# A change to a kernel

A Trainium2 kernel in raw Bass. Each change is traced through the code before it is run; then its result is given, and at the end why.

## The inputs

From the reference program:

~~~python
D_MODEL = 1024
BATCH = 1
SEQ = 256
DEPTH = 2
N_MIXERS = 2
N_ATTN_LAYERS = (DEPTH + 1) // 2
N_MLSTM_LAYERS = DEPTH // 2
DA_HEADS = 8
DA_HEAD_DIM = 64
DA_V_DIM = 2 * DA_HEAD_DIM
DA_PROJ = 3 * DA_HEADS * 2 * DA_HEAD_DIM
Q_BLOCK = 128
REL_BUCKETS = 32
REL_MAX_DIST = 128
ML_HEADS = 4
ML_V_DIM = D_MODEL // ML_HEADS
ML_QK_DIM = ML_V_DIM // 2
ML_CHUNK = 64
CONV_WIDTH = 4
ML_QK_WIDTH = 2 * ML_HEADS * ML_QK_DIM
ML_V_WIDTH = ML_HEADS * ML_V_DIM
ML_PROJ = ML_QK_WIDTH + 2 * ML_V_WIDTH + 2 * ML_HEADS
D_FF = 4 * D_MODEL
EPS = 1e-6
DEPTH_2 = 1
PLE_DIM = 256
RET_HEADS = 4
RET_QK_DIM = 256
RET_V_DIM = 512
RET_CHUNK = 128
MLA_HEADS = 8
MLA_NOPE_DIM = 128
MLA_ROPE_DIM = 64
MLA_QK_DIM = MLA_NOPE_DIM + MLA_ROPE_DIM
MLA_V_DIM = 128
MLA_Q_LORA = 384
MLA_KV_LORA = 256
ATTN_BLOCK = 128
D_FF_2 = 4 * D_MODEL
ROPE_BASE = 10000.0
RMS_EPS = 1e-6
RET_QK_W = RET_HEADS * RET_QK_DIM
RET_V_W = RET_HEADS * RET_V_DIM
MLA_V_W = MLA_HEADS * MLA_V_DIM
def setup_inputs(seed=0):
    out = dict(first_inputs(seed))
    for name, value in second_inputs(seed + 1).items():
        if name != "x":
            out[name + "_2"] = value
    return out
def setup_inputs(seed=0):
    import zlib
    import numpy as np
    out = dict(_drawn_inputs(seed))
    spreads = {}
    factors = {'mlstm_b_i': 64.0,
     'mlstm_conv_b': 8.0,
     'mlstm_head_norm': 2.814,
     'ret_norm_2': 10.796,
     'q_lat_norm_2': 8.0,
     'kv_lat_norm_2': 4.75,
     'q_norm_2': 8.0,
     'k_norm_2': 8.0,
     'norm_ple_2': 146.935,
     'norm_mlp_2': 3.539}
    for name, (base, spread) in spreads.items():
        noise = np.random.default_rng([zlib.crc32(name.encode()), seed]).standard_normal(out[name].shape)
        drawn = base * np.exp(spread * noise) if base else spread * noise
        out[name] = __import__('jax').numpy.asarray(drawn.astype(out[name].dtype))
    for name, factor in factors.items():
        out[name] = (out[name] * factor).astype(out[name].dtype)
    return out
~~~

## The kernel

This version passes the check below. Parts that the changes do not touch are left out, as marked.

~~~python
import math
from contextlib import ExitStack
import numpy as np
import concourse.bass as bass
from concourse import mybir
F32 = mybir.dt.float32
F32R = mybir.dt.float32r
BF16 = mybir.dt.bfloat16
I32 = mybir.dt.int32
ALU = mybir.AluOpType
ACT = mybir.ActivationFunctionType
AXIS = mybir.AxisListType.X
P = 128
S = 256
TT = S // P
D = 1024
DC = D // P
FF = 4 * D
HALF = 512
# ... lines 20 to 22 left out
RING = 8
AHEAD = 6
AHEAD_0 = AHEAD - 1
DA_H, DA_D = 8, 64
# ... lines 27 to 29 left out
MLA_H, NOPE, ROPE = 8, 128, 64
MLA_QK = NOPE + ROPE
Q_LORA, KV_LORA = 384, 256
# ... lines 33 to 36 left out
SCORE = 3 * P
# ... lines 38 to 40 left out
GAIN = {}
# ... lines 42 to 72 left out
def schedule(w):
    groups, stream = {}, []
    count = [0]
    def group(name, weight, col, ncols, source, nchunks, act, dve, rows=0, per=2, last=None):
# ... lines 77 to 91 left out
    def mlp(which, w1, w2):
        stream.append(("mlp", count[0], w1, w2, which))
        mlps.append(count[0])
        count[0] += 2 * 4 * (FF // HALF)
# ... lines 96 to 119 left out
    at = np.cumsum([0, D, D, 2 * D, 2 * D, Q_LORA, KV_LORA + ROPE, D, D]).tolist()
# ... lines 121 to 148 left out
    mlp(2, w["w_up_2"], w["w_down_2"])
    assert groups["ao1"]["index"] % 2 and groups["mw1"]["index"] % 2 and groups["wo1"]["index"] % 2
    for n in range(2):
        group(f"pl{n}", w["w_ple_2"], n * HALF, HALF, "pT", 2, 2, 0)
# ... lines 153 to 156 left out
    for g in groups.values():
        act, dve = act + g["act"], dve + g["dve"]
        g["act_end"], g["dve_end"] = act, dve
        by_index.append(g)
    return groups, by_index, stream, mlps
def turns():
# ... lines 163 to 167 left out
    pairs = [2] * (DC // 2)
    split("x0", pairs)
    order.append(("gains", 1, 0))
    for name in ("q0", "k0", "q1", "k1"):
# ... lines 172 to 178 left out
    split("x1", pairs)
    split("x2", pairs)
# ... lines 181 to 184 left out
    split("yT", pairs)
    split("x3", pairs)
    split("x5", pairs)
# ... lines 188 to 198 left out
    split("roT", pairs + pairs)
    split("moT", pairs)
    split("mixT", pairs)
    split("x6", pairs)
    split("pT", [2])
    split("x7", pairs)
    table, act, dve = {}, 0, 0
    for i, (name, a, d) in enumerate(order):
        table[name] = dict(index=i, act=act, dve=dve, act_end=act + a, dve_end=dve + d)
# ... lines 208 to 210 left out
def turn_of(source, c):
    if source == "latq":
        name = "lat"
    elif source == "latkv":
        name, c = "lat", c + Q_LORA // P
    else:
        name = source
    return f"{name}.{c // 2 * 2}", c % 2
def build(nc, w, out):
    groups, group_list, stream, mlps = schedule(w)
    turn, turn_list = turns()
    total_units = stream[-1][1] + 1
    NX = 8
    with ExitStack() as ctx:
        def sb(name, shape, dt=F32, scope=ctx):
            return scope.enter_context(nc.sbuf_tensor(name, [P, *shape], dt))
        def sem(name):
            return ctx.enter_context(nc.semaphore(name))
        x = sb("x", [TT, D])
        with ExitStack() as ph:
# ... lines 231 to 238 stand in the diff
        gains = sb("gains", [P])
        trig = sb("trig", [2, TT, NINV])
        zeros = sb("zeros", [HALF], BF16)
        mhalf = sb("mhalf", [2 * DA_H])
        ssx = sb("ssx", [NX, TT])
        msx = sb("msx", [NX, TT])
# ... lines 245 to 250 left out
        with ExitStack() as ph:
# ... lines 252 to 254 left out
            da_v = sb("da_v", [TT, D], scope=ph)
# ... lines 256 to 259 left out
            da_o = sb("da_o", [TT, D], scope=ph)
# ... lines 261 to 279 left out
            pos_f = sb("pos_f", [TT], scope=ph)
            inv = sb("inv", [NINV], scope=ph)
            fgain_t = sb("fgain_t", [DC], scope=ph)
        with ExitStack() as ph:
            sb("below_angles", [2 * TT * HALF + 2 * DA_H * S + TT * D + DA_H * SCORE + 4 * SCORE + DA_H * SCORE
                                + 2 * SCORE], scope=ph)
# ... lines 286 to 293 stand in the diff
            p_sb = sb("p_sb", [TT, 2 * P], scope=ph)
            p_hi = sb("p_hi", [2, S], F32R, scope=ph)
            p_lo = sb("p_lo", [2, S], F32R, scope=ph)
            ple = sb("ple", [TT, D], scope=ph)
            gate = sb("gate", [TT, D], scope=ph)
            gained = gate
        with ExitStack() as ph:
            ml_qk = sb("ml_qk", [2, TT, HALF], scope=ph)
            ml_t = sb("ml_t", [2 * ML_H, S], scope=ph)
            ml_v = sb("ml_v", [TT, ML_H, ML_V + 1], scope=ph)
            ml_o = sb("ml_o", [TT, D], scope=ph)
            ml_n = sb("ml_n", [TT, ML_H, ML_V + 1], scope=ph)
            ml_w = sb("ml_w", [ML_H, SCORE], scope=ph)
# ... lines 307 to 318 left out
        ph = ctx
# ... lines 320 to 345 left out
        lo_sb = flat_q[:, 0:TT * D].rearrange("p (t n) -> p t n", t=TT)
# ... lines 347 to 365 left out
        with ExitStack() as ph:
            gm = sb("gm", [TT, D], scope=ph)
            gr = sb("gr", [TT, D], scope=ph)
            b_hi = sb("b_hi", [2 * DC, S], F32R, scope=ph)
            b_lo = sb("b_lo", [2 * DC, S], F32R, scope=ph)
        pair = [ctx.enter_context(nc.psum_tensor(f"pair{i}", [P, TT, HALF], F32)) for i in range(2)]
# ... lines 372 to 377 stand in the diff
        unit_used = sem("unit_used")
        group_act = sem("group_act")
        group_dve = sem("group_dve")
        turn_filled = sem("turn_filled")
        turn_act = sem("turn_act")
        turn_dve = sem("turn_dve")
# ... lines 384 to 409 left out
        trig_ready = sem("trig_ready")
        da_scored = sem("da_scored")
        da_biased = sem("da_biased")
        da_maxed = sem("da_maxed")
        da_exped = sem("da_exped")
# ... lines 415 to 423 stand in the diff
        down_half = sem("down_half")
        fgain_loaded = sem("fgain_loaded")
        ml_loaded = sem("ml_loaded")
        ml_abs = sem("ml_abs")
        ml_ln = sem("ml_ln")
# ... lines 429 to 466 left out
        bias_dram = nc.dram_tensor("bias_scratch", (DA_H, SCORE), F32, kind="Internal").ap()
        bias_rep = nc.dram_tensor("bias_replicas", (P, DA_H, SCORE), F32, kind="Internal").ap()
        def own_order(eng, step):
            count = [0]
            def mark(ins):
                ins.then_inc(step, 1)
                count[0] += 1
                return count[0]
            def wait(n=None):
                eng.wait_ge(step, count[0] if n is None else n)
# ... lines 477 to 484 left out
        def wait_group(eng, name):
            eng.wait_ge(unit_used, groups[name]["units"][-1][0] + 1)
        def group_ps(name):
            return pair[groups[name]["index"] % 2]
        def turn_bank(name):
            return turn_ps[:, turn[name]["index"] % 2, :]
        def wait_turn(eng, name):
            eng.wait_ge(turn_filled, turn[name]["index"] + 1)
        OPERAND = {"x0": (a_hi, a_lo, 0), "x2": (a_hi, a_lo, 0), "x5": (a_hi, a_lo, 0), "x7": (a_hi, a_lo, 0),
                   "oT": (o_hi, o_lo, 0), "yT": (y_hi, y_lo, 0), "latq": (lat_hi, lat_lo, 0),
                   "latkv": (lat_hi, lat_lo, Q_LORA // P), "roT": (b_hi, b_lo, 0), "moT": (a_hi, a_lo, 0),
                   "mixT": (b_hi, b_lo, 0), "pT": (p_hi, p_lo, 0)}
        SPLIT = {"x0": (a_hi, a_lo, "attn_norm", 0), "x1": (a_hi, a_lo, "mlp_norm", 0),
                 "x2": (a_hi, a_lo, "mlstm_norm", 0), "x3": (a_hi, a_lo, "mlp_norm", DC),
                 "x5": (a_hi, a_lo, "norm_mix_2", 0), "x6": (a_hi, a_lo, "norm_mlp_2", 0),
                 "x7": (a_hi, a_lo, "norm_ple_2", 0), "oT": (o_hi, o_lo, "attn_subln", None),
                 "yT": (y_hi, y_lo, "mlstm_head_norm", 0),
                 "lat": (lat_hi, lat_lo, "q_lat_norm_2", 0), "roT": (b_hi, b_lo, "ret_norm_2", 0),
                 "moT": (a_hi, a_lo, None, 0), "mixT": (b_hi, b_lo, None, 0), "pT": (p_hi, p_lo, None, 0)}
        def split_parts(name):
            base, c0 = name.split(".")
            hi, lo, g, at = SPLIT[base]
            c0 = int(c0)
            n = turn[name]["act_end"] - turn[name]["act"]
            for j in range(n):
                c = c0 + j
                scale = None if g is None else gain(g, 0 if at is None else at + c)
                yield turn_bank(name)[:, j * S:(j + 1) * S], hi[:, c, :], lo[:, c, :], scale
        def run_group(name, each, slots=None, part=slice(None)):
# ... lines 514 to 524 left out
        def _(sp):
# ... lines 526 to 529 left out
            def load(k, src, chunks, ncols, it=None):
                if it is not None or k >= RING:
                    used = k - RING + 1
                    sp.wait_ge(unit_used, used if it is None else it * RING + used)
                dst = raw[:, k % RING, 0:chunks * ncols].rearrange("p (c n) -> p c n", n=ncols)
                sp.dma_start(dst, src).then_inc(landed[k % RING], 16)
            def load_up(w1, k, i, it=None):
                cols = slice(i * HALF, (i + 1) * HALF) if it is None else bass.ds(it * HALF, HALF)
                rows = w1.rearrange("(c p) n -> p c n", p=P)
                for u in range(4):
                    load(k + u, rows[:, 2 * u:2 * u + 2, cols], 2, HALF, it)
            def load_down(w2, k, i, it=None):
                for u in range(4):
                    at = i * HALF + u * P if it is None else it * HALF + (u * P - HALF)
                    src = w2[at:at + P, :] if it is None else w2[bass.ds(at, P), :]
                    load(k + u, src.rearrange("p (c n) -> p c n", c=1), 1, D, it)
            def load_small():
                for name, rows in GAIN_ROWS[1:]:
                    at = GAIN[name]
                    sp.dma_start(gain_rows[at:at + rows, :], gain_source(name)).then_inc(gains_loaded, 16)
                sp.dma_start(square[:, 1:, :], w["c_square"][:, 1:, :]).then_inc(squares_loaded, 16)
            for item in stream:
                if item[0] == "unit":
                    _, k, src, chunks, ncols = item
                    load(k, src, chunks, ncols)
                    if k == RING - 1:
# ... lines 556 to 563 left out
            for n in range(2):
                for tt in range(TT):
                    sp.wait_ge(out_ready, 2 * n + tt + 1)
                    sp.dma_start(out[0, tt * P:(tt + 1) * P, n * HALF:(n + 1) * HALF],
                                 gate[:, tt, n * HALF:(n + 1) * HALF]).then_inc(out_stored, 16)
            sp.wait_ge(out_stored, 64)
        @block.tensor
        def _(pe):
            seen = {"source": 0}
            next_turn = [0]
            def product(o, hi, lo, whi, wlo, start, stop):
                pe.matmul(o, hi, whi, start=start, stop=False)
                pe.matmul(o, hi, wlo, start=False, stop=False)
                return pe.matmul(o, lo, whi, start=False, stop=stop)
            def wait_source(source, c):
                name, j = turn_of(source, c)
                value = turn[name]["dve"] + j + 1
                if value > seen["source"]:
                    pe.wait_ge(turn_dve, value)
                    seen["source"] = value
            def open_turn(name):
                assert turn[name]["index"] == next_turn[0], name
                next_turn[0] += 1
                if turn[name]["index"] >= 2:
                    before = turn_list[turn[name]["index"] - 2]
                    if before["act_end"] > before["act"]:
                        pe.wait_ge(turn_act, before["act_end"])
                    if before["dve_end"] > before["dve"]:
                        pe.wait_ge(turn_dve, before["dve_end"])
                return turn_bank(name)
            def transposed(name, sources):
                bank = open_turn(name)
                for j, src in enumerate(sources):
                    last = pe.transpose(bank[:, j * P:(j + 1) * P], src, ident)
# ... lines 598 to 600 left out
            def x_turn(v, c):
                if v == 0:
                    pe.wait_ge(x_loaded[c // 4], 16)
                elif v == 5:
                    pe.wait_ge(x_ready, x_version(4, 2 if c < 4 else 4))
                else:
                    pe.wait_ge(x_ready, x_version(v, 2 if c < 4 else 4))
                transposed(f"x{v}.{c}", chunks_of(x, c, 2))
            def open_pair(name):
                i = groups[name]["index"]
                if i >= 2:
# ... lines 612 to 614 left out
                    if before["dve"]:
                        pe.wait_ge(group_dve, before["dve_end"])
                return group_ps(name)
            def dense(name, slots=None, part=slice(None)):
                g = groups[name]
                ps = group_ps(name) if part.start else open_pair(name)
                hi, lo, c_at = OPERAND[g["source"]]
                ncols, last_c = g["ncols"], g["units"][-1][1] + g["units"][-1][2] - 1
                def unit(u):
                    k, c0, n = u
                    wait_source(g["source"], c0 + n - 1)
                    pe.wait_ge(lo_ready, k + 1)
                    for tt in range(TT):
                        for j in range(n):
                            c = c0 + j
                            cols = slice(j * ncols, (j + 1) * ncols)
                            rows = slice(tt * P, (tt + 1) * P)
                            last = product(ps[:, tt, 0:ncols], hi[:, c_at + c, rows], lo[:, c_at + c, rows],
# ... lines 633 to 696 stand in the diff
                                    last.then_inc(unit_used, 1)
                            if n == 0 and tt == 1:
                                last.then_inc(down_half, 1)
                            if n == 1 and tt == 0:
                                last_slot()
                def down_step(k, h, it=None):
                    pe.wait_ge(hid_lo, at(h + TT, it, TT))
                    for u in range(4):
                        pe.wait_ge(lo_ready, at(k + u + 1, it, RING))
                        for tt in range(TT):
                            rows = slice(tt * P, (tt + 1) * P)
                            for n in range(2):
                                cols = slice(n * HALF, (n + 1) * HALF)
                                slot = (k + u) % RING
                                last = product(down[n][:, tt, :], h_hi[:, u, rows], h_lo[:, u, rows],
                                               w_hi[:, slot, cols], w_lo[:, slot, cols], False, False)
                        last.then_inc(unit_used, 1)
                up_first(k0)
# ... lines 715 to 725 stand in the diff
            bank = open_turn("gains0")
            pe.transpose(bank[:, 0:DC], gain_rows[0:DC, :], ident[0:DC, 0:DC]).then_inc(turn_filled, 1)
            def setup_slot():
                pe.wait_ge(squares_loaded, 16)
                pe.wait_ge(gains_loaded, 16 * (len(GAIN_ROWS) - 1))
                transposed("gains", [gain_rows[:, :]])
# ... lines 732 to 735 left out
            x_turn(0, 0)
            x_turn(0, 2)
            x_turn(0, 4)
            def qk_turns(name, n):
                pe.wait_ge(group_act, groups[name]["act_end"])
                for half in range(2):
                    cols = [qk_sb[:, n, tt, (2 * half + j) * P:(2 * half + j + 1) * P]
                            for j in range(2) for tt in range(TT)]
                    transposed(f"{name}{'ab'[half]}", cols)
            def da_score(h):
# ... lines 746 to 749 left out
                pe.wait_ge(turn_act, turn["k0b" if h < 4 else "k1b"]["act_end"])
                for m in range(2):
                    rows = slice(DA_D * m, DA_D * (m + 1))
                    pe.matmul(score[:, m, WIDE], da_q[rows, h, P:S], da_k[rows, h, :], start=True, stop=True)
                    last = pe.matmul(score[:, m, TALL], da_q[rows, h, 0:P], da_k[rows, h, 0:P], start=True, stop=True)
# ... lines 755 to 758 left out
            def da_value(h):
                bank = open_turn(f"av{h}")
                pe.wait_ge(turn_act, turn[f"ap{h}"]["act_end"])
# ... lines 762 to 770 left out
            dense("q0", {0: lambda: x_turn(0, 6), 2: setup_slot})
            dense("k0")
            qk_turns("q0", 0)
            dense("q1", {1: lambda: qk_turns("k0", 1), 2: lambda: da_score(0), 3: lambda: da_score(1)})
# ... lines 775 to 785 left out
            ao_units(dense, [lambda: values(4), lambda: (probs(6), da_out_turn(4)), lambda: values(6),
                             lambda: da_out_turn(6), None, None, lambda: (x_turn(1, 0), x_turn(1, 2)), None])
            first, second = slice(0, 2), slice(2, 4)
            mlp(0, "x1", {0: lambda: (x_turn(1, 4), x_turn(1, 6))},
                lambda: (x_turn(2, 0), x_turn(2, 2)))
# ... lines 791 to 850 left out
            def ret_score(h):
                if h >= 2:
                    pe.wait_ge(ret_decayed, h - 1)
                pe.wait_ge(turn_dve, turn["rk1b"]["dve_end"])
# ... lines 855 to 878 left out
            def mla_score(h):
# ... lines 880 to 883 left out
                pe.wait_ge(turn_act, turn["mkn3"]["act_end"])
                pe.wait_ge(turn_dve, turn["mkr1"]["dve_end"])
                rows = slice(ROPE * (h % 2), ROPE * (h % 2 + 1))
                for cols, q, k in ((WIDE, slice(P, S), slice(0, S)), (TALL, slice(0, P), slice(0, P))):
                    o = score[:, h % 2, cols]
                    pe.matmul(o, lq_n[:, h, q], lk_n[:, h, k], start=True, stop=False)
                    last = pe.matmul(o, lq_t[rows, h // 2, q], lk_t[rows, h // 2, k], start=False, stop=True)
# ... lines 891 to 894 left out
            def mla_value(h):
                bank = open_turn(f"lv{h}")
                pe.wait_ge(turn_act, turn[f"lp{h}"]["act_end"])
# ... lines 898 to 908 left out
            dense("cq", {1: lambda: (x_turn(5, 4), x_turn(5, 6))}, first)
# ... lines 910 to 948 left out
            def mo_turn(c):
                pe.wait_ge(turn_act, turn["lv7"]["act_end"])
# ... lines 951 to 957 left out
            dense("bm1", {2: lambda: mix_turn(0), 3: lambda: mix_turn(2)})
            dense("wo0", {1: lambda: (mix_turn(4), mix_turn(6))}, first)
            dense("wo1", None, slice(0, 1))
            dense("wo0", None, second)
            dense("wo1", {2: lambda: (x_turn(6, 0), x_turn(6, 2))}, slice(1, 4))
# ... lines 963 to 970 stand in the diff
            dense("pg0", {0: lambda: (x_turn(7, 4), x_turn(7, 6))})
            dense("pg1")
        @block.scalar
        def _(act):
            mark, own = own_order(act, act_step)
# ... lines 976 to 983 left out
            def split_unit(k, it=None):
                if it is not None or k >= RING:
                    used = k - RING + 1
                    act.wait_ge(unit_used, used if it is None else it * RING + used)
                land = 16 * (k // RING + 1)
                act.wait_ge(landed[k % RING], land if it is None else it * 16 + land)
                n = sizes.get(k, UNIT) if it is None else UNIT
                act.activation(w_hi[:, k % RING, 0:n], raw[:, k % RING, 0:n], ACT.Copy).then_inc(hi_ready, 1)
            def split_until(k):
                while split_to[0] <= min(k, total_units - 1):
                    split_unit(split_to[0])
                    split_to[0] += 1
            def split_turn(name):
                wait_turn(act, name)
                for src, hi, _, scale in split_parts(name):
                    if scale is None:
                        act.activation(hi, src, ACT.Copy).then_inc(turn_act, 1)
                    else:
                        act.activation(hi, src, ACT.Copy, scale=scale).then_inc(turn_act, 1)
            first, second = slice(0, 2), slice(2, 4)
            def x_squares(v):
                if v == 0:
                    for half in x_loaded:
                        act.wait_ge(half, 16)
# ... lines 1008 to 1011 left out
                for tt in range(TT):
                    square_sum((gained if v == 5 else x)[:, tt, :], ssx[:, v, tt:tt + 1], slice(0, D), x_squared,
                               TT * (v - (v > 4)) + tt + 1)
            def dense(name, slots=None, part=slice(None), ahead=AHEAD):
                run_group(name, lambda u: split_until(u[0] + ahead), slots, part)
            def empty(name, outs, func=ACT.Copy, scales=None):
                wait_group(act, name)
                for tt in range(TT):
                    ps = group_ps(name)[:, tt, 0:groups[name]["ncols"]]
                    ps = ps if len(outs[tt].shape) == 2 else ps.rearrange("p (a b) -> p a b", a=outs[tt].shape[1])
                    if scales is None:
                        act.activation(outs[tt], ps, func).then_inc(group_act, 1)
                    else:
                        act.activation(outs[tt], ps, func, scale=scales[tt]).then_inc(group_act, 1)
            def row_norm(v):
                return [rstd[:, v, tt:tt + 1] for tt in range(TT)]
            def mlp(m, meanwhile=None):
                k0, steps = mlps[m], FF // HALF
                h0 = m * steps * TT
# ... lines 1031 to 1055 stand in the diff
                    step_tail(k0 - 4, i)
                step(k0 + 4 + RING * (steps - 2), h0 + TT * (steps - 1))
                split_to[0] = k0 + 8 * steps
            act.dma_start(gain_rows[0:DC, :], gain_source(GAIN_ROWS[0][0])).then_inc(gains0_loaded, 16)
            act.dma_start(square[:, 0, :], w["c_square"][:, 0, :]).then_inc(const_loaded, 16)
            wait_turn(act, "gains0")
            act.activation(gains[:, 0:DC], turn_bank("gains0")[:, 0:DC], ACT.Copy).then_inc(turn_act, 1)
            act.wait_ge(turn_act, 1)
            split_turn("x0.0")
            split_until(0)
            split_turn("x0.2")
            split_until(1)
            def setup_slot():
                wait_turn(act, "gains")
                act.activation(gains[:, DC:], turn_bank("gains")[:, DC:P], ACT.Copy).then_inc(turn_act, 1)
                act.wait_ge(turn_act, turn["gains"]["act_end"])
# ... lines 1072 to 1085 left out
            def da_probs(h):
                wait_turn(act, f"ap{h}")
                act.activation(da_pt[:, h % 2, :], turn_bank(f"ap{h}")[:, 0:SCORE], ACT.Copy).then_inc(turn_act, 1)
            def da_value(h):
                wait_turn(act, f"av{h}")
                for tt in range(TT):
                    square_sum(turn_bank(f"av{h}")[:, tt * P:(tt + 1) * P], da_ss[:, h // 2, tt, h % 2:h % 2 + 1],
                               slice(0, P), turn_act, turn[f"av{h}"]["act"] + tt + 1)
            empty_qk = lambda name, n: empty(name, [qk_sb[:, n, tt, :] for tt in range(TT)], scales=row_norm(0))
            def copy_heads(name, dst, h0):
                for half in range(2):
                    turn_name = f"{name}{'ab'[half]}"
                    wait_turn(act, turn_name)
                    act.activation(dst[:, h0 + 2 * half:h0 + 2 * half + 2, :],
                                   turn_bank(turn_name).rearrange("p (h s) -> p h s", h=2), ACT.Copy)\
# ... lines 1101 to 1105 left out
            dense("k0")
            empty_qk("k0", 1)
            copy_heads("q0", da_q, 0)
            dense("q1", {1: lambda: copy_heads("k0", da_k, 0), 3: lambda: da_exp(0)})
# ... lines 1110 to 1126 left out
            empty("v1", [da_v[:, tt, HALF:D] for tt in range(TT)], scales=row_norm(0))
# ... lines 1128 to 1133 left out
            mlp(0)
# ... lines 1135 to 1139 left out
            dense("gate")
            act.wait_ge(rstd_ready, 3)
            empty("gate", [gate_in[:, tt, :] for tt in range(TT)], scales=row_norm(2))
# ... lines 1143 to 1163 left out
            def silu(b):
                act.wait_ge(turn_dve, turn[f"conv{b}"]["dve_end"])
                two = ml_t[:, 2 * b:2 * b + 2, :]
                act.activation(two, two, ACT.Silu).then_inc(ml_silu, 1)
            def ml_square(h):
                for tt in range(TT):
                    name = f"mv{h}.{tt}"
                    wait_turn(act, name)
                    act.activation(ml_n[:, tt, h, :], turn_bank(name)[:, 0:ML_V + 1], ACT.Copy).then_inc(turn_act, 1)
# ... lines 1173 to 1237 left out
            def mla_probs(h):
                wait_turn(act, f"lp{h}")
                act.activation(l_pt[:, h % 2, :], turn_bank(f"lp{h}")[:, 0:SCORE], ACT.Copy).then_inc(turn_act, 1)
            def mla_value(h):
                wait_turn(act, f"lv{h}")
                act.wait_ge(l_reced, h + 1)
                for tt in range(TT):
                    act.activation(lo_sb[:, tt, h * P:(h + 1) * P], turn_bank(f"lv{h}")[:, tt * P:(tt + 1) * P],
                                   ACT.Copy, scale=l_rec[:, h % 2, 1 - tt:2 - tt]).then_inc(turn_act, 1)
# ... lines 1247 to 1307 left out
            empty("gm1", [gm[:, tt, HALF:D] for tt in range(TT)], ACT.Sigmoid, row_norm(5))
# ... lines 1309 to 1311 left out
            empty("gr1", [gr[:, tt, HALF:D] for tt in range(TT)], ACT.Sigmoid, row_norm(5))
# ... lines 1313 to 1319 left out
            dense("wo1", {2: lambda: (split_turn("x6.0"), split_turn("x6.2"))}, slice(1, 4))
            split_turn("x6.4")
            split_turn("x6.6")
            x_squares(6)
            mlp(2, lambda: split_turn("pT.0"))
# ... lines 1325 to 1331 left out
            for n in range(2):
# ... lines 1333 to 1338 left out
                empty(f"pg{n}", [gate[:, tt, cols] for tt in range(TT)], ACT.Sigmoid, row_norm(7))
        @block.vector
        def _(dve):
# ... lines 1342 to 1344 left out
            def split_unit(k, it=None):
                dve.wait_ge(hi_ready, k + 1 if it is None else it * RING + (k + 1))
                n = sizes.get(k, UNIT) if it is None else UNIT
                dve.tensor_tensor(w_lo[:, k % RING, 0:n], raw[:, k % RING, 0:n], w_hi[:, k % RING, 0:n],
                                  ALU.subtract).then_inc(lo_ready, 1)
            def split_until(k):
                while split_to[0] <= min(k, total_units - 1):
                    split_unit(split_to[0])
                    split_to[0] += 1
            def dense(name, slots=None, part=slice(None), ahead=AHEAD):
                run_group(name, lambda u: split_until(u[0] + ahead), slots, part)
            def split_turn(name):
                dve.wait_ge(turn_act, turn[name]["act_end"])
                for src, hi, lo, scale in split_parts(name):
                    if scale is None:
                        dve.tensor_tensor(lo, src, hi, ALU.subtract).then_inc(turn_dve, 1)
                    else:
                        dve.scalar_tensor_tensor(lo, src, scale, hi.bitcast(F32), ALU.mult, ALU.subtract)\
                            .then_inc(turn_dve, 1)
            def copy_turn(name, dst, src):
                if turn[name]["act_end"] > turn[name]["act"]:
                    dve.wait_ge(turn_act, turn[name]["act_end"])
                else:
                    wait_turn(dve, name)
                dve.tensor_copy(dst, src).then_inc(turn_dve, 1)
            def invert(v):
                dve.wait_ge(rstd_ready, v + 1)
                dve.reciprocal(inv_ms[:, v, :], msx[:, v, :]).then_inc(inv_ready, 1)
            first, second = slice(0, 2), slice(2, 4)
            def mlp(m, v, meanwhile=None):
                k0, steps = mlps[m], FF // HALF
                h0 = m * steps * TT
# ... lines 1377 to 1399 stand in the diff
                    step(k0 - 4, h0, i)
                    step_tail(k0 - 4, i)
                step(k0 + 4 + RING * (steps - 2), h0 + TT * (steps - 1))
                split_to[0] = k0 + 8 * steps
                split_until(k0 + 8 * steps + 2)
                dve.wait_ge(inv_ready, m + 1)
            def mlp_out(m, v, n):
                if n == 0:
                    dve.wait_ge(down_half, m + 1)
                else:
                    dve.wait_ge(unit_used, mlps[m] + 8 * (FF // HALF))
                cols = slice(n * HALF, (n + 1) * HALF)
                for tt in range(TT):
                    dve.scalar_tensor_tensor(x[:, tt, cols], down[n][:, tt, :], inv_ms[:, v, tt:tt + 1],
                                             x[:, tt, cols], ALU.mult, ALU.add).then_inc(x_ready, 1)
# ... lines 1415 to 1420 left out
            def add_to_x(name, n):
                wait_group(dve, name)
                cols = slice(n * HALF, (n + 1) * HALF)
                for tt in range(TT):
                    dve.tensor_tensor(x[:, tt, cols], x[:, tt, cols], group_ps(name)[:, tt, :], ALU.add)\
                        .then_inc(x_ready, 1)
            def rotate(o1, o2, t1, t2, x1, x2, cos, sin):
# ... lines 1428 to 1432 left out
                mark(dve.tensor_tensor(o1, o1, t1, ALU.subtract))
                own()
                return dve.tensor_tensor(o2, o2, t2, ALU.add)
# ... lines 1436 to 1441 left out
            def setup_slot():
# ... lines 1443 to 1445 left out
                dve.tensor_reduce(lam_s[:, :], lam_prod[:, :, :], AXIS, ALU.add).then_inc(lam_sum, 1)
                dve.wait_ge(fgain_t_loaded, 16)
                dve.wait_ge(turn_act, turn["gains"]["act_end"])
# ... lines 1449 to 1453 left out
                mark(dve.scalar_tensor_tensor(neg_lam[:, :], lam_e[:, 1:2], LAMBDA_INIT, lam_e[:, 0:1],
                                              ALU.subtract, ALU.subtract))
            k_flat = turns_k[:, :, :, :].rearrange("p a t n -> p (a t n)")
            a_flat = ang[:, :, :, :].rearrange("p a t n -> p (a t n)")
            def angles():
# ... lines 1459 to 1465 left out
                for a in range(2):
                    mark(dve.tensor_scalar(turns_k[:, a, :, :], ang[:, a, :, :], 1 / TWO_PI, 0.25 * a,
                                           ALU.mult, ALU.add))
                for step in (ROUND, -ROUND):
                    own()
                    mark(dve.tensor_scalar(turns_k[:, :, :, :], turns_k[:, :, :, :], step, None, ALU.add))
            def reduced_angles():
                for part in (PI_A, PI_B, PI_C):
                    own()
                    mark(dve.scalar_tensor_tensor(a_flat, k_flat, -part, a_flat, ALU.mult, ALU.add))
                own()
                mark(dve.tensor_scalar(ang[:, 1, :, :], ang[:, 1, :, :], TWO_PI / 4, None, ALU.add))
                own()
                dve.tensor_scalar(a_flat, a_flat, PI_SAFE, -PI_SAFE, ALU.min, ALU.max).then_inc(angles_ready, 1)
            def da_logits(h):
# ... lines 1481 to 1484 left out
                dve.scalar_tensor_tensor(da_e[:, b, :, :], score[:, :, 0:SCORE], DA_D ** -0.5,
                                         spread_to(bias[:, h, :], 1, [2, SCORE]), ALU.mult, ALU.add)\
# ... lines 1487 to 1525 left out
            def da_scale(h):
                dve.wait_ge(da_norm, h // 2 + 1)
                dve.wait_ge(turn_dve, turn[f"av{h + 1}"]["dve_end"])
# ... lines 1529 to 1551 left out
            def ml_gates():
                dve.wait_ge(group_act, groups["gate"]["act_end"])
# ... lines 1554 to 1597 left out
            def ml_arguments():
                dve.wait_ge(ml_spread, 2)
                for src, dst in ((slice(0, P), slice(0, P)), (slice(P, S), TALL)):
                    dve.tensor_tensor(ml_w[:, :, dst], spread_to(causal_t, 1, [ML_H, P]), spread[:, :, src],
                                      ALU.subtract).then_inc(ml_args, 1)
            def convolve(b):
                name = f"conv{b}"
                dve.wait_ge(turn_act, turn[name]["act_end"])
                done = [0, 0]
                for shift in range(1, CONV):
                    for j in range(2):
# ... lines 1609 to 1615 left out
                        if shift == CONV - 1 and j == 1:
                            ins.then_inc(turn_dve, 1)
# ... lines 1618 to 1624 left out
            def ml_denominators(half):
                two = slice(2 * half, 2 * half + 2)
                dve.wait_ge(turn_act, turn[f"mv{2 * half + 1}.1"]["act_end"])
# ... lines 1628 to 1638 left out
            def ml_finish(half):
                two = slice(2 * half, 2 * half + 2)
                dve.wait_ge(ml_norm, half + 1)
                mark(dve.tensor_tensor(r_sc[:, :, two], r_dinv[:, :, two], r_r[:, :, two], ALU.mult))
                own()
                dve.wait_ge(group_act, groups[f"mo{half}"]["act_end"])
# ... lines 1645 to 1675 left out
            def x4_squares(tt):
                dve.wait_ge(gained_ready, 4)
                dve.tensor_tensor_reduce(out=flat_q[:, tt * D:(tt + 1) * D], in0=x[:, tt, :], in1=x[:, tt, :], scale=1.0, scalar=0.0, op0=ALU.mult,
                                         op1=ALU.add, accum_out=ssx[:, 4, tt:tt + 1]).then_inc(x4_squared, 1)
# ... lines 1680 to 1721 left out
            def gate_out(n):
                dve.wait_ge(ret_norm, 1)
                dve.wait_ge(group_act, groups[f"rg{n}"]["act_end"])
                dve.wait_ge(group_dve, groups["ret3"]["dve_end"])
# ... lines 1726 to 1746 left out
            def mla_q(tt):
# ... lines 1748 to 1754 left out
                half = ROPE // 2
                cos, sin = (spread_to(trig[:, i, tt, P:], 1, [MLA_H, half]) for i in (1, 0))
                rotate(rot[:, tt, :, 0:half], rot[:, tt, :, half:], prod[:, tt, :, 0:half], prod[:, tt, :, half:],
                       part[:, :, 0:half], part[:, :, half:], cos, sin).then_inc(lq_ready, 1)
# ... lines 1759 to 1774 left out
            def mla_logits(h):
# ... lines 1776 to 1779 left out
                dve.tensor_tensor(l_e[:, b, :], score[:, b, 0:SCORE], mask[:, :], ALU.add).then_inc(l_masked, 1)
# ... lines 1781 to 1784 left out
            def mla_recip(h):
                dve.wait_ge(l_exped, h + 1)
                if h >= 2:
                    dve.wait_ge(turn_act, turn[f"lv{h - 2}"]["act_end"])
# ... lines 1789 to 1843 left out
            def mix_mla(n):
# ... lines 1845 to 1849 left out
                for tt in range(TT):
                    dve.wait_ge(group_dve, groups[f"bm{n}"]["dve_end"] - 1 + tt)
# ... lines 1852 to 1883 left out
        def _(pool):
            mark, own = own_order(pool, pool_step)
            def factor(dst, means, sums, scale, eps, done):
# ... lines 1887 to 1889 left out
                half = mhalf[:, 0:math.prod(shape)]
                if len(shape) == 2:
                    half = half.rearrange("p (a b) -> p a b", a=shape[0])
                pool.tensor_tensor(dst, means, half, ALU.pow).then_inc(done, 1)
# ... lines 1894 to 1917 left out
            rows = bass.AP(bias_dram.tensor, 0, [[0, P], [SCORE, DA_H], [1, 3 * P - 1]])
            pool.dma_start(bias_rep[:, :, 0:3 * P - 1], rows).then_inc(bias_stored, 16)
# ... lines 1920 to 1924 left out
            for n in range(DA_H // 2):
                pool.wait_ge(turn_act, turn[f"av{2 * n + 1}"]["act_end"])
# ... lines 1927 to 1934 left out
            for half in range(2):
                two = slice(2 * half, 2 * half + 2)
                pool.wait_ge(ml_ms, half + 1)
# ... lines 1938 to 2014 left out
~~~

## The check

Each version is built for the chip and then run in the instruction-level simulator with its race detector on. The run must end, and the outputs must be finite and agree with the reference within bounds. A version can fail by a data race, a semaphore race, a deadlock, NaN or inf, wrong values, a read of memory that it has not written, or a refusal by the build. The simulator fills memory that was never written with NaN and refuses most reads of bytes that still belong to an earlier tile.

## Change 1, to the kernel above

~~~diff
--- before.py
+++ after.py
@@ -231,8 +231,8 @@
             raw = sb("raw", [RING, UNIT], scope=ph)
         w_lo = sb("w_lo", [RING, UNIT], F32R)
         w_hi = sb("w_hi", [RING, UNIT], F32R)
-        a_hi = sb("a_hi", [DC, S], F32R)
-        a_lo = sb("a_lo", [DC, S], F32R)
+        a_both = sb("a_both", [DC, 2, S], F32R)
+        a_hi, a_lo = (a_both[:, :, i, :] for i in range(2))
         junk = sb("junk", [D], BF16)
         square = sb("square", [5, P])
         ident, ones, triu, causal, causal_t = (square[:, i, :] for i in range(5))
@@ -286,8 +286,8 @@
             ang = sb("ang", [2, TT, NINV], scope=ph)
             turns_k = sb("turns_k", [2, TT, NINV], scope=ph)
         with ExitStack() as ph:
-            relu = sb("relu", [TT, HALF], scope=ph)
-            hid = sb("hid", [TT, HALF], scope=ph)
+            up_sum = sb("up_sum", [HALF // P, S], scope=ph)
+            hid = sb("hid", [HALF // P, S], scope=ph)
             h_hi = sb("h_hi", [HALF // P, S], F32R, scope=ph)
             h_lo = sb("h_lo", [HALF // P, S], F32R, scope=ph)
             final_gain = sb("final_gain", [D], scope=ph)
@@ -372,6 +372,7 @@
         turn_ps = ctx.enter_context(nc.psum_tensor("turn_ps", [P, 2, HALF], F32))
         score = ctx.enter_context(nc.psum_tensor("score", [P, 2, HALF], F32))
         down = [pair[1], score]
+        ups = [pair[0], turn_ps]
         landed = [sem(f"landed{i}") for i in range(RING)]
         hi_ready = sem("hi_ready")
         lo_ready = sem("lo_ready")
@@ -415,9 +416,8 @@
         da_mixed = sem("da_mixed")
         da_norm = sem("da_norm")
         da_scaled = sem("da_scaled")
-        up_relu = sem("up_relu")
+        up_summed = sem("up_summed")
         hid_ready = sem("hid_ready")
-        hid_turned = sem("hid_turned")
         hid_hi = sem("hid_hi")
         hid_lo = sem("hid_lo")
         up_half = sem("up_half")
@@ -633,64 +633,54 @@
                                            w_hi[:, k % RING, cols], w_lo[:, k % RING, cols], c == 0, c == last_c)
                     last.then_inc(unit_used, 1)
                 run_group(name, unit, slots, part)
-            def mlp(m, source, slots, last_slot):
+            def mlp(m, source, slots, last_slot, last_split=None):
                 k0 = mlps[m]
                 steps = FF // HALF
                 h0 = m * steps * TT
                 def at(value, it, per):
                     return value if it is None else it * per + value
-                def up(k, it):
+                def up_unit(k, u, pairs):
+                    slot = (k + u) % RING
+                    for j in range(2):
+                        c = 2 * u + j
+                        for i in pairs:
+                            for b in range(2):
+                                at_col = j * HALF + (2 * i + b) * P
+                                cols = slice(at_col, at_col + P)
+                                pe.matmul(ups[i][:, b, :], w_hi[:, slot, cols], a_both[:, c, :, :],
+                                          start=c == 0, stop=False)
+                                last = pe.matmul(ups[i][:, b, S:], w_lo[:, slot, cols], a_hi[:, c, :],
+                                                 start=False, stop=c == DC - 1)
+                    return last
+                def up(k, h, it):
                     for u in range(4):
                         pe.wait_ge(lo_ready, at(k + u + 1, it, RING))
-                        for tt in range(TT):
-                            for j in range(2):
-                                c = 2 * u + j
-                                rows, cols = slice(tt * P, (tt + 1) * P), slice(j * HALF, (j + 1) * HALF)
-                                slot = (k + u) % RING
-                                last = product(pair[0][:, tt, :], a_hi[:, c, rows], a_lo[:, c, rows],
-                                               w_hi[:, slot, cols], w_lo[:, slot, cols], c == 0, c == DC - 1)
-                        last.then_inc(unit_used, 1)
+                        if u == 0:
+                            pe.wait_ge(up_summed, at(h, it, 2))
+                        up_unit(k, u, range(2)).then_inc(unit_used, 1)
                 def up_first(k):
-                    def products(u, tt):
-                        for j in range(2):
-                            c = 2 * u + j
-                            rows, cols = slice(tt * P, (tt + 1) * P), slice(j * HALF, (j + 1) * HALF)
-                            slot = (k + u) % RING
-                            last = product(pair[0][:, tt, :], a_hi[:, c, rows], a_lo[:, c, rows],
-                                           w_hi[:, slot, cols], w_lo[:, slot, cols], c == 0, c == DC - 1)
-                        return last
-                    for u in range(2):
+                    for u in range(4):
                         wait_source(source, 2 * u + 1)
                         pe.wait_ge(lo_ready, k + u + 1)
-                        products(u, 0)
-                        products(u, 1).then_inc(unit_used, 1)
+                        last = up_unit(k, u, [0])
+                        if u == 3:
+                            last.then_inc(up_half, 1)
                         if u in slots:
                             slots[u]()
-                    for u in range(2, 4):
-                        wait_source(source, 2 * u + 1)
-                        pe.wait_ge(lo_ready, k + u + 1)
-                        last = products(u, 0)
-                    last.then_inc(up_half, 1)
-                    for u in range(2, 4):
-                        products(u, 1).then_inc(unit_used, 1)
-                    if 3 in slots:
-                        slots[3]()
-                def turn_hidden(h, it=None):
-                    for tt in range(TT):
-                        pe.wait_ge(hid_ready, at(h + tt + 1, it, TT))
-                        for c in range(HALF // P):
-                            last = pe.transpose(turn_ps[:, tt, c * P:(c + 1) * P], hid[:, tt, c * P:(c + 1) * P], ident)
-                        last.then_inc(hid_turned, 1)
+                    if last_split:
+                        pe.wait_ge(turn_dve, turn[last_split]["dve_end"])
+                    for u in range(4):
+                        up_unit(k, u, [1]).then_inc(unit_used, 1)
                 def down_last(k, h):
                     pe.wait_ge(lo_ready, k + 4)
                     for n in range(2):
                         cols = slice(n * HALF, (n + 1) * HALF)
                         for tt in range(TT):
                             rows = slice(tt * P, (tt + 1) * P)
-                            if n == 0:
-                                pe.wait_ge(hid_lo, h + tt + 1)
                             for u in range(4):
                                 slot = (k + u) % RING
+                                if n == 0 and tt == 0 and u % 2 == 0:
+                                    pe.wait_ge(hid_lo, h + u // 2 + 1)
                                 last = product(down[n][:, tt, :], h_hi[:, u, rows], h_lo[:, u, rows],
                                                w_hi[:, slot, cols], w_lo[:, slot, cols], False, u == 3)
                                 if n == 1 and tt == 1:
@@ -715,11 +705,9 @@
                 for n in range(2):
                     for tt in range(TT):
                         pe.matmul(down[n][:, tt, :], zeros[:, 0:P], zeros[:, :], start=True, stop=False)
-                turn_hidden(h0)
                 with pe.Fori(1, steps) as i:
-                    up(k0 - 4, i)
+                    up(k0 - 4, h0, i)
                     down_step(k0, h0 - TT, i)
-                    turn_hidden(h0, i)
                 down_last(k0 + 60, h0 + TT * (steps - 1))
             pe.wait_ge(const_loaded, 16)
             pe.wait_ge(gains0_loaded, 16)
@@ -963,8 +951,8 @@
             def p_turn():
                 pe.wait_ge(p_loaded, 16 * TT)
                 transposed("pT.0", chunks_of(p_sb, 0, 2))
-            mlp(2, "x6", {0: lambda: (x_turn(6, 4), x_turn(6, 6)), 3: p_turn},
-                lambda: (x_turn(7, 0), x_turn(7, 2)))
+            mlp(2, "x6", {0: lambda: (x_turn(6, 4), x_turn(6, 6)), 1: p_turn},
+                lambda: (x_turn(7, 0), x_turn(7, 2)), "pT.0")
             for n in range(2):
                 pe.wait_ge(x_ready, x_version(7, 2))
                 dense(f"pl{n}")
@@ -1031,25 +1019,20 @@
                 def at(value, it, per):
                     return value if it is None else it * per + value
                 def step(k, h, it=None):
-                    for tt in range(TT):
-                        if it is None and k == k0 and tt == 0:
-                            act.wait_ge(up_half, m + 1)
-                        else:
-                            act.wait_ge(unit_used, at(k + 4, it, RING))
-                        act.activation(relu[:, tt, :], pair[0][:, tt, :], ACT.Relu).then_inc(up_relu, 1)
-                        if it is None and k == k0 and tt == 0 and meanwhile:
-                            meanwhile()
-                    for u in range(4):
+                    for u in range(2):
                         split_unit(k + 8 + u, it)
-                    for tt in range(TT):
-                        act.wait_ge(hid_turned, at(h + tt + 1, it, TT))
-                        act.activation(h_hi[:, :, tt * P:(tt + 1) * P],
-                                       turn_ps[:, tt, :].rearrange("p (c s) -> p c s", s=P), ACT.Copy)\
+                    for i in range(2):
+                        act.wait_ge(hid_ready, at(h + i + 1, it, TT))
+                        act.activation(h_hi[:, 2 * i:2 * i + 2, :], hid[:, 2 * i:2 * i + 2, :], ACT.Copy)\
                             .then_inc(hid_hi, 1)
+                    for u in range(2, 4):
+                        split_unit(k + 8 + u, it)
                 def step_tail(k, it=None):
                     for u in range(4):
                         split_unit(k + 12 + u, it)
                 split_until(k0 + 7)
+                if meanwhile:
+                    meanwhile()
                 step(k0, h0)
                 with act.Fori(1, steps - 1) as i:
                     step(k0 - 4, h0, i)
@@ -1377,23 +1360,33 @@
                 def at(value, it, per):
                     return value if it is None else it * per + value
                 def step(k, h, it=None):
-                    for tt in range(TT):
-                        dve.wait_ge(up_relu, at(h + tt + 1, it, TT))
-                        dve.scalar_tensor_tensor(hid[:, tt, :], pair[0][:, tt, :], 0.0, relu[:, tt, :],
-                                                 ALU.max, ALU.mult).then_inc(hid_ready, 1)
-                        if it is None and k == k0 and tt == 0 and meanwhile:
-                            meanwhile()
-                    for u in range(4):
+                    for i in range(2):
+                        if it is None and k == k0 and i == 0:
+                            dve.wait_ge(up_half, m + 1)
+                        else:
+                            dve.wait_ge(unit_used, at(k + 4, it, RING))
+                        dve.tensor_tensor(up_sum[:, 2 * i:2 * i + 2, :], ups[i][:, :, 0:S], ups[i][:, :, S:], ALU.add)\
+                            .then_inc(up_summed, 1)
+                    for i in range(2):
+                        dve.wait_ge(up_summed, at(h + i + 1, it, TT))
+                        half = up_sum[:, 2 * i:2 * i + 2, :]
+                        dve.scalar_tensor_tensor(hid[:, 2 * i:2 * i + 2, :], half, 0.0, half, ALU.max, ALU.mult)\
+                            .then_inc(hid_ready, 1)
+                    for u in range(2):
                         split_unit(k + 8 + u, it)
-                    for tt in range(TT):
-                        dve.wait_ge(hid_hi, at(h + tt + 1, it, TT))
-                        rows = slice(tt * P, (tt + 1) * P)
-                        dve.tensor_tensor(h_lo[:, :, rows], turn_ps[:, tt, :].rearrange("p (c s) -> p c s", s=P),
-                                          h_hi[:, :, rows], ALU.subtract).then_inc(hid_lo, 1)
+                    for i in range(2):
+                        dve.wait_ge(hid_hi, at(h + i + 1, it, TT))
+                        rows = slice(2 * i, 2 * i + 2)
+                        dve.tensor_tensor(h_lo[:, rows, :], hid[:, rows, :], h_hi[:, rows, :].bitcast(F32),
+                                          ALU.subtract).then_inc(hid_lo, 1)
+                    for u in range(2, 4):
+                        split_unit(k + 8 + u, it)
                 def step_tail(k, it=None):
                     for u in range(4):
                         split_unit(k + 12 + u, it)
                 split_until(k0 + 7)
+                if meanwhile:
+                    meanwhile()
                 step(k0, h0)
                 invert(v)
                 with dve.Fori(1, steps - 1) as i:
~~~

### Trace

1. Hunks in order.
 - a_hi and a_lo become strided views of one a_both [DC, 2, S] tile.
 - relu [2, 512] becomes up_sum [4, 256]; hid becomes [4, 256].
 - ups = [pair[0], turn_ps] is a new list.
 - Semaphore up_relu becomes up_summed; hid_turned is removed.
 - PE mlp: up_unit, up and up_first produce the hidden layer already transposed into four banks; turn_hidden is removed; down_last waits per two chunks of h.
 - The PE loop becomes up, down_step only; the third mlp moves p_turn to slot 1 and passes "pT.0".
 - ACT step: no Relu; two splits, h_hi from hid, two splits; meanwhile moves before step.
 - DVE step: up_sum, hid, two splits, h_lo from hid, two splits; meanwhile moves too.

2. Space. a_both holds 8*2*256 elements, equal to the two old tiles. up_sum has 1024 fp32 elements as relu had, and hid keeps 1024. No growth; closed.

3. Is the up arithmetic right? The stationary operand is `w_hi[:, slot, cols]` [128, 128] and the moving one is `a_both[:, c, :, :]`, 2*256 = 512 columns, one bank. Columns 0..255 collect w_hi*a_hi and columns 256..511 collect w_hi*a_lo; the second matmul adds w_lo*a_hi to `S:`. With c == 0, start clears the bank's bits and sets those of all 512 columns, so the following matmul at `S:` accumulates. DVE adds `[0:S]` and `[S:]`. That is the old three-term product. at_col = j*512 + (2i+b)*128 selects chunk 2i+b, and up_sum rows 2i:2i+2 hold those chunks. `half, 0.0, half, ALU.max, ALU.mult` gives relu squared. Values close. Columns 0..255 never get stop=True; the Trainium skill says the last flag has no observable effect on hardware (PSUM page).

4. The up_sum add takes both inputs from PSUM: `ups[i][:, :, 0:S], ups[i][:, :, S:]`. Is this legal? The PSUM page of the Trainium skill says a VectorE instruction may take at most one tensor input from PSUM; given two, trn2 reads the second as zeros and reports no error. The instruction is `dve.tensor_tensor(up_sum..., ups.. , ups.., ALU.add)`, so both tensor inputs are in PSUM. On the chip the low-order correction terms would be lost. That is a real fault against the page. Whether the builder refuses it is not printed. The old code had `pair[0]` with SBUF relu, thus one PSUM input, so the passing code shows nothing on this point.

5. Turn banks. In the first mlp, x_turn(1,4) and (1,6) use turn_ps during up_first, while pairs [0] writes pair[0] only. Before pairs [1], wait_source at u = 3 asks for c = 7, which is turn x1.6's dve + 2, its dve_end; x1.4 is earlier on DVE. So turn_ps is free. In the third mlp pT.0 follows x6.6, and `pe.wait_ge(turn_dve, turn[last_split]["dve_end"])` covers it. ACT and DVE run meanwhile after split_until(k0+7), which needs only unit_used >= k0, and PE fills pT.0 after unit k0+1. There is no cycle.

6. Reuse of ups by PE. `pe.wait_ge(up_summed, at(h, it, 2))` with h = h0: trip 1 needs h0+2, trip 3 needs h0+6, trip 7 needs h0+14. Each equals all the adds of earlier steps. After the loop, down_last waits hid_lo h+1 and h+2, which follow the adds on DVE, so x_turn in last_slot writes turn_ps safely. Closed.

7. Reuse of up_sum and hid. In a later step the write of up_sum follows, on DVE, the previous wait on hid_hi. That wait implies ACT finished reading hid, and ACT had waited for hid_ready, so the hid instruction had finished reading up_sum. Closed.

8. Reuse of h_hi and h_lo. The old ACT wrote h_hi after `act.wait_ge(hid_turned, ...)`, and the transposes stood on PE after down_step of the previous step. That wait is removed; does another one cover PE's reads? Take k0 = K, h0 = H.
 - Step 0: ACT writes h_hi at hid_ready H+1, H+2; DVE writes h_lo, bringing hid_lo to H+2.
 - PE trip 1: up(K-4) uses units K+4..K+7 and leaves unit_used at K+8. Then down_step(K, H-2, 1) waits hid_lo >= H+2 and lo_ready K+9..K+12, and reads h_hi and h_lo of step 0. Its increments take unit_used to K+9..K+12.
 - ACT trip 1, step(K-4, H, 1): the two splits have k = K+4 and K+5, used = K-3 and K-2, so the waits are unit_used >= K+5 and K+6. Next comes `act.wait_ge(hid_ready, ...)` at H+3, then the h_hi write.
 - DVE gives hid_ready H+3 after `dve.wait_ge(unit_used, at(k + 4, it, RING))` = K+8 and up_summed H+3.

9. So ACT's write needs at most unit_used K+8, the completion of up. down_step's reads are acknowledged only by K+9..K+12. The first ACT wait reaching K+12 is in step_tail: k = K+8+u gives used K+1+u, plus 8, hence K+9..K+12. It stands after the h_hi write in the same trip. The other two splits, K+7 and K+8, also come after the write and would not cover it.

10. Middle trip 3: step_tail of trip 2 reached K+20; up(3) ends at K+24; down_step(3) reads step 2's h_hi until K+28. ACT's write waits for K+24. The same gap appears. The final straight-line step uses k = K+4+8*6 = K+52: it waits unit_used K+56 through hid_ready, while Fori trip 7's down_step on PE ends at K+60. Every trip is open.

11. Could PE's down_step have finished anyway? It starts right after up and holds 4*2*2*3 = 48 matmuls of 512 columns. DVE needs two adds and a product before the first hid_ready, then ACT writes chunks 0 and 1. By the TensorE page of the Trainium skill each such matmul streams 512 columns, so 48 of them take several microseconds, against one or two for the DVE work. The reads by `h_hi[:, u, rows]` at u = 0..3 are still under way. DVE's h_lo write waits only on hid_hi and has the same gap.

12. Remaining places. lo_ready for trip 1 needs splits K+8..K+11, all issued in step 0, so nothing deadlocks. up_half is incremented by the last pair[0] matmul, and DVE then reads pair[0] while PE writes turn_ps, in different banks. hid_lo, hid_hi and hid_ready still count two per step.

13. Ranking: the unordered overwrite of h_hi against PE's down_step is met in trip 1 of the first mlp, on every schedule, and a race detector should report it. The add with two PSUM inputs is executed earlier, but a refusal or a changed value from it rests on checks not printed. The forecast is a data race on h_hi, with h_lo alike.

Verdict before the run: it fails with a data race (chance of passing: 4 in 100).

### Result

The version was refused by the build.

~~~text
AssertionError: tensor_tensor: in0 and in1 cannot both be in PSUM; an instruction reads at most one non-scalar input from PSUM (copy one to SBUF first)
  line 1323, in build: @block.vector
  line 1543, in _: mlp(0, 1)
  line 1390, in mlp: step(k0, h0)
  line 1368, in step: dve.tensor_tensor(up_sum[:, 2 * i:2 * i + 2, :], ups[i][:, :, 0:S], ups[i][:, :, S:], ALU.add)\
~~~

## Trying a fix

Step 4: `in0` and `in1` are `ups[i][:, :, 0:S]` and `ups[i][:, :, S:]`, both PSUM, in `step(k0, h0)`. One half must reach SBUF first, on DVE with a completion wait. Steps 8 to 10 add a second fault: `h_hi` needs a wait for the previous `down_step`.

~~~diff
--- before.py
+++ after.py
@@ -417,4 +417,5 @@
         da_norm = sem("da_norm")
         da_scaled = sem("da_scaled")
+        up_copied = sem("up_copied")
         up_summed = sem("up_summed")
         hid_ready = sem("hid_ready")
@@ -1022,4 +1023,6 @@
                     for u in range(2):
                         split_unit(k + 8 + u, it)
+                    if it is not None or k != k0:
+                        act.wait_ge(unit_used, at(k + 8, it, RING))
                     for i in range(2):
                         act.wait_ge(hid_ready, at(h + i + 1, it, TT))
@@ -1366,6 +1369,8 @@
                         else:
                             dve.wait_ge(unit_used, at(k + 4, it, RING))
-                        dve.tensor_tensor(up_sum[:, 2 * i:2 * i + 2, :], ups[i][:, :, 0:S], ups[i][:, :, S:], ALU.add)\
-                            .then_inc(up_summed, 1)
+                        dve.tensor_copy(up_sum[:, 2 * i:2 * i + 2, :], ups[i][:, :, S:]).then_inc(up_copied, 1)
+                        dve.wait_ge(up_copied, at(h + i + 1, it, TT))
+                        dve.tensor_tensor(up_sum[:, 2 * i:2 * i + 2, :], ups[i][:, :, 0:S],
+                                          up_sum[:, 2 * i:2 * i + 2, :], ALU.add).then_inc(up_summed, 1)
                     for i in range(2):
                         dve.wait_ge(up_summed, at(h + i + 1, it, TT))
~~~

The add now has one PSUM input, and `up_copied` counts two per step like `up_summed`. ACT waits for K+12 in trip 1 and K+60 in the last step, exactly the end of the preceding `down_step`, which needs only earlier splits and `hid_lo`, so no cycle forms. `hid_hi` carries the order to `h_lo`. No tile grows, and the semaphore count equals the original's. The risk is left-out code that reuses the turn banks or the aliased SBUF. Chance of passing: 80 in 100.

The patched version passed the check.

The run confirms that the patched version builds and passes the simulator with its race detector; it was not run on a chip. The staged add cures the refusal. The `unit_used` wait supplies the order that steps 8 to 10 found missing, though no run tested that hunk alone. That wait removes the overlap of ACT's `h_hi` write with the previous `down_step`. The kernel before change 1 did not allow it either, since its transposes stood behind `down_step` on PE. DVE gains a copy and a wait per half. The copy did not have to be on DVE: ScalarE can read PSUM as well, and could have staged the half under a semaphore.

## Why change 1 failed

The Trainium skill's PSUM page gives the deciding rule: a VectorE instruction takes at most one tensor input from PSUM. The builder enforces it while the instruction is created, so no loop trip or semaphore value plays a part. Before the change, ACT wrote the Relu of `pair[0]` into SBUF `relu`, and DVE combined that with `pair[0]`, so only one input was in PSUM.

On a chip. The build refuses this version, so no program exists and nothing reaches a chip.

The trace in hindsight. Step 4 found the exact line and rule, then left the outcome open with "Whether the builder refuses it is not printed". Step 13 ranked the `h_hi` race above it for that reason. The check's own list names "a refusal by the build". A refusal precedes every simulated event, so a certain breach of an operand rule that the builder enforces, visible in the operands when the instruction is built, should have outranked any race. Step 13 is false in saying that the add "is executed earlier", since it was never executed, and in forecasting a report from the race detector, which never ran on this version.

The race of steps 8 to 11 is a second fault by the printed order, and no run showed it, because the build stopped first. A recount agrees: in trip 1 ACT's `h_hi` write needs only K+8, while `down_step` reads until K+12. The patched version does not have the gap.

To carry over. When a change replaces an SBUF-staged value by a direct PSUM read, count the PSUM tensor inputs of each VectorE instruction; a pointer scalar does not count. Two of them in one instruction such as `tensor_tensor` break a stated operand rule, which the builder was seen here to check for `tensor_tensor`, so forecast a build refusal there ahead of any ordering fault.
